# A change to a kernel

A Trainium2 kernel in Tile for eight cores. Each change is traced through the code before it is run; then its result is given, and at the end why.

## The inputs

From the reference program:

~~~python
D_MODEL = 1024
BATCH = 1
SEQ = 2048
DEPTH = 1
MIX_WIDTH = D_MODEL
HEAD_DIM = 64
RWKV_WIDTH = MIX_WIDTH // 2
ATTN_WIDTH = MIX_WIDTH - RWKV_WIDTH
RWKV_HEADS = RWKV_WIDTH // HEAD_DIM
ATTN_HEADS = ATTN_WIDTH // HEAD_DIM
DECAY_LORA = 64
AAA_LORA = 64
GATE_LORA = 128
DILATED_PAIRS = ((128, 1), (512, 4), (2048, 16))
ATTN_BLOCK = 128
D_FF = -(-8 * D_MODEL // (3 * 256)) * 256
NORM_EPS = 1e-6
GN_EPS = 64e-5
RWKV_SHIFT_COLS = 3 * RWKV_WIDTH + DECAY_LORA + AAA_LORA + GATE_LORA
IN_COLS = RWKV_SHIFT_COLS + 3 * ATTN_WIDTH
kernel_name = 'hybrid_rwkv7_dilated_attn'
_first_inputs = setup_float32
_narrow_inputs = setup_float32
~~~

The reference program's inputs, by name, type and shape, before any split over the cores:

~~~text
x: bfloat16 [1, 2048, 1024]
mix_norm_g: bfloat16 [1, 1024]
w_in: bfloat16 [1, 1024, 3328]
mu_shift: bfloat16 [1, 1792]
decay_w0: bfloat16 [1, 512]
decay_w2: bfloat16 [1, 64, 512]
iclr_a0: bfloat16 [1, 512]
iclr_a2: bfloat16 [1, 64, 512]
gate_g2: bfloat16 [1, 128, 512]
k_k: bfloat16 [1, 512]
k_a: bfloat16 [1, 512]
r_k: bfloat16 [1, 8, 64]
ln_x_w: bfloat16 [1, 512]
ln_x_b: bfloat16 [1, 512]
attn_out_g: bfloat16 [1, 512]
w_out: bfloat16 [1, 1024, 1024]
ffn_norm_g: bfloat16 [1, 1024]
w_gate: bfloat16 [1, 1024, 2816]
w_up: bfloat16 [1, 1024, 2816]
w_down: bfloat16 [1, 2816, 1024]
final_norm_g: bfloat16 [1024]
~~~

## The kernel

This version passes the check below. Parts that the changes do not touch are left out, as marked.

~~~python
import concourse.bass as bass
import concourse.tile as tile
from concourse import mybir
from concourse.libnrt import ArmIdentity, get_dma_mask_from_physical
FP = mybir.dt.float32
BF = mybir.dt.bfloat16
ACT = mybir.ActivationFunctionType
ALU = mybir.AluOpType
AX = mybir.AxisListType
P = 128
SEQ = 2048
D = 1024
DFF = 2816
NF = DFF // P
NT = SEQ // P
GROUPS = [list(range(8))]
DECAY_C = 0.6065306597126334
NEG = -1.0e30
NPRE = 3
def routes():
    arms = [ArmIdentity(k, n=512) for k in range(512)]
    place = {(a.node_id_4, a.logical): a.pa for a in arms}
    found = {}
    for a in arms:
        rank = a.logical % 8
        to = place[a.node_id_4, a.logical - rank]
        found[int(a)] = (rank, to, get_dma_mask_from_physical(a.pa.phys, to.phys))
    return found
# ... lines 29 to 43 left out
def kernel(tc, ins, outs):
    nc = tc.nc
    out = outs[0]
    V, S, G, T = nc.vector, nc.scalar, nc.gpsimd, nc.tensor
    pid = nc.sync.partition_id()
    def act(o, i, f, **kw):
        return S.activation(o, i, f, **kw)
    with tc.sbuf_pool(name="keep", bufs=1) as keep:
        def bank(shape=(P, 512), dt=FP, tag="p"):
            return psp.tile(list(shape), dt, tag=tag, bufs=banks[tag], name=tag)
        ident = keep.tile([P, P], BF, name="ident")
        G.memset(ident[:], 1.0)
        G.affine_select(ident[:], ident[:], [[1, P]], ALU.is_equal, 0.0, base=0, channel_multiplier=-1)
        eps6 = keep.tile([P, 1], FP, name="eps6")
        G.memset(eps6[:], 1e-6)
        usc = keep.tile([P, 1], FP, name="usc")
        G.memset(usc[:], 0.125)
        G.memset(usc[64:65, :], 1e-3)
        mhalf = keep.tile([P, 8], FP, name="mhalf")
        G.memset(mhalf[:], -0.5)
        ycat = keep.tile([P, 2, 8, 2, 64], BF, name="ycat")
        xo = keep.tile([P, 2, D], BF, name="xo")
        rc = [keep.tile([P, 8, P], BF, name=f"rc{m}") for m in range(2)]
        qT = keep.tile([P, SEQ], BF, name="qT")
        kT = keep.tile([P, SEQ], BF, name="kT")
        lx = keep.tile([P, 2, SEQ], BF, name="lx")
        PmB = [[keep.tile([P, 4, P], BF, name=f"PmB{g}{l}") for l in range(6)] for g in range(2)]
        wt_cm = tc.sbuf_pool(name="wts", bufs=1, side="right")
        wts = wt_cm.__enter__()
        wgs = [wts.tile([P, 8, 256], BF, name=f"wg{i}") for i in range(NPRE)]
        wus = [wts.tile([P, 8, 256], BF, name=f"wu{i}") for i in range(NPRE)]
# ... lines 75 to 78 left out
        rkT = mid2.tile([P, SEQ], BF, name="rkT")
        vvT = mid2.tile([P, SEQ], BF, name="vvT")
        lor, xg = lx[:, 0, :], lx[:, 1, :]
        bh = mid.tile([P, NT, 64], BF, name="bh")
        kh = mid.tile([P, NT, 64], BF, name="kh")
        qy = mid.tile([64, SEQ], BF, name="qy")
        Sst = mid.tile([64, NT, 64], BF, name="Sst")
        tgs = [mid.tile([P, 4, 4, P], BF, name=f"tg{g}") for g in range(4)]
        vv = mid.tile([P, NT, 193], BF, name="vv")
        vt, vc = vv[:, :, 0:64], vv[:, :, 64:128]
        va = [vv[:, :, 128:193]] + [mid.tile([P, NT, 65], BF, name=f"va{i}")[:] for i in (1, 2)]
        S32 = [mid.tile([64, 64], FP, name=f"S32{i}") for i in range(2)]
        bm4 = mid.tile([P, 4], BF, name="bm4")
        e32 = mid.tile([P, 32], BF, name="e32")
        Cv = mid.tile([P, 192], BF, name="Cv")
        Ck = mid.tile([P, 192], BF, name="Ck")
# ... lines 95 to 99 left out
        with tc.sbuf_pool(name="pa", bufs=1) as pa:
# ... lines 101 to 104 left out
            first = pa.tile([P, 8], BF, name="first")
            V.memset(first[:], 1.0)
            V.memset(first[:, 0:1], 0.0)
            xp = pa.tile([P, 8], BF, name="xp")
            nc.sync.dma_start(xp[:], xin[0, bass.ds((pid * 256 + 2047) % 2048, 1), :].rearrange("o (k p) -> p (o k)", p=P))
            pmask = pa.tile([P, 1], BF, name="pmask")
            nc.sync.dma_start(pmask[:], first[:, bass.ds(pid, 1)])
            g_mix = prm.tile([P, 8], BF, name="g_mix")
            nc.sync.dma_start(g_mix[:], ins["mix_norm_g"][0, :].rearrange("(k p) -> p k", p=P))
            w_in = pa.tile([P, 8, 640], BF, name="w_in")
            def load_w(dst, ncol, off):
                nc.sync.dma_start(
                    w_in[:, :, dst : dst + ncol],
                    wi[0, :, bass.ds(off, ncol)].rearrange("(k p) c -> p k c", p=P),
                )
            nc.sync.dma_start(w_in[:, :, 384:640], wi[0, :, 1536:1792].rearrange("(k p) c -> p k c", p=P))
            mu_b = prm.tile([P, 4], BF, name="mu_b")
# ... lines 122 to 130 left out
            bd = prm.tile([P, P], BF, name="bd")
# ... lines 132 to 134 left out
            g2 = prm.tile([P, 64], BF, name="g2")
            nc.sync.dma_start(g2[:], ins["gate_g2"][0])
            brow = prm.tile([P, 4, 2, 64], BF, name="brow")
# ... lines 138 to 140 left out
            hp = prm.tile([P, 5, 64], BF, name="hp")
# ... lines 142 to 146 left out
            lnw = prm.tile([P, 4], BF, name="lnw")
# ... lines 148 to 150 left out
            g_ffn = prm.tile([P, 8], BF, name="g_ffn")
            nc.sync.dma_start(g_ffn[:], ins["ffn_norm_g"][0, :].rearrange("(k p) -> p k", p=P))
            gfin = prm.tile([P, D], BF, name="gfin")
            nc.sync.dma_start(gfin[:], ins["final_norm_g"][:].partition_broadcast(P))
            hTo = pa.tile([P, 8, 257], BF, name="hTo")
            hT = pa.tile([P, 8, SEQ], BF, name="hT")
            ssq = pa.tile([P, 4], FP, name="ssq")
            rst = pa.tile([P, 3], FP, name="rst")
            junk = pa.tile([P, 3, D], BF, name="junk")
            gmf = prm.tile([P, 8], FP, name="gmf")
            ones_f = pa.tile([P, P], FP, name="ones_f")
# ... lines 162 to 168 left out
            m_incl = keep.tile([P, P], BF, name="m_incl")
            m_str = keep.tile([P, P], BF, name="m_str")
            m_suf = keep.tile([P, P], BF, name="m_suf")
            m_low = keep.tile([P, P], BF, name="m_low")
# ... lines 173 to 187 left out
            for m in range(2):
                dg = pa.tile([P, P], BF, name=f"dg{m}")
# ... lines 190 to 195 left out
            for d2 in range(4):
# ... lines 197 to 200 left out
                for d in range(2):
                    q = 2 * d2 + d
                    if d:
                        act(hTo[:, q, 1:257], pt[:, d, :], ACT.Copy, scale=gmf[:, q : q + 1])
                    else:
                        V.tensor_scalar(hTo[:, q, 1:257], pt[:, d, :], gmf[:, q : q + 1], None, ALU.mult)
                cc.remote_dma_broadcast_einops(hT[:, 2 * d2 : 2 * d2 + 2, :], hTo[:, 2 * d2 : 2 * d2 + 2, 1:257], remote_sem=recv[d2], repeat="R p d t -> S p d (R t)")
            rp = pa.tile([P, 1], FP, name="rp")
# ... lines 209 to 211 left out
            for b in (2, 4, 8, 16, 32, 64):
                m = keep.tile([P, P], BF, name=f"lvl{b}")
# ... lines 214 to 220 left out
            lvl1t = keep.tile([P, P], BF, name="lvl1t")
# ... lines 222 to 225 left out
            mb_q = keep.tile([P, 3, P], BF, name="mb_q")
# ... lines 227 to 230 left out
            mb_k = keep.tile([P, 2, P], BF, name="mb_k")
# ... lines 232 to 234 left out
            ones_b = keep.tile([P, P], BF, name="ones_b")
            G.memset(ones_b[:], 1.0)
            row0 = keep.tile([P, P], BF, name="row0")
# ... lines 238 to 245 left out
            V.tensor_copy(Cv[:, 0:64], ident[:, 0:64])
            V.tensor_copy(Cv[:, 128:192], ident[:, 64:128])
            V.memset(Cv[0:64, 64:128], -1.0 / 64)
            V.memset(Cv[64:128, 64:128], 0.0)
            V.tensor_tensor(Cv[:, 64:128], Cv[:, 64:128], ident[:, 0:64], ALU.add)
            V.tensor_copy(Ck[:, 0:128], ident[:])
            for t in tgs:
                V.memset(t[:, :, 0::2, :], 0.0)
            for i in range(3):
                V.memset(va[i][:, :, 64:65], 1.0)
            V.memset(Sst[:, 0, :], 0.0)
            V.memset(S32[0][:], 0.0)
            mu_f = prm.tile([P, 4], FP, name="mu_f")
            mu1 = prm.tile([P, 4], FP, name="mu1")
            V.tensor_copy(mu_f[:, 2:4], mu_b[:, 2:4])
            V.tensor_scalar(mu1[:, 2:4], mu_b[:, 2:4], -1.0, 1.0, ALU.mult, ALU.add)
            lo = pa.tile([P, 2, 256], BF, name="lo")
            for q in range(2):
                pl = bank([P, 257])
                for k in range(8):
                    T.matmul(pl[:], w_in[:, k, 384 + q * P : 512 + q * P], hTo[:, k, :], start=(k == 0), stop=(k == 7))
                tmp = pa.tile([P, 512], FP, tag="tmp", bufs=3, name="tmp")
                act(tmp[:, 0:256], pl[:, 1:257], ACT.Copy, scale=mu1[:, 2 + q : 3 + q])
                V.scalar_tensor_tensor(lo[:, q, :], pl[:, 0:256], mu_f[:, 2 + q : 3 + q], tmp[:, 0:256], ALU.mult, ALU.add)
            act(lo[0:64, 0, :], lo[0:64, 0, :], ACT.Tanh)
            act(lo[:, 1, :], lo[:, 1, :], ACT.Sigmoid)
            cc.remote_dma_broadcast_einops(lx[:], lo[:], remote_sem=recv[4], repeat="R p q t -> S p q (R t)")
            for d2 in range(4):
                cc.wait_inc(recv[d2], 16, acquire=[hT[:, 2 * d2 : 2 * d2 + 2, :]])
            cc.wait_inc(recv[4], 16, acquire=[lx[:]])
            cc_cm.__exit__(None, None, None)
            def after(t):
                G.memset(t, 0.0)
            for i in range(NPRE):
                after(wgs[i][:, 0, 0:1])
                after(wus[i][:, 0, 0:1])
            for t in (*PmB[0], *PmB[1]):
                G.tensor_copy(t[:], ident[:].unsqueeze(1).to_broadcast([P, 4, P]))
            man_cm.__exit__(None, None, None)
            def load_gu(t, name, i):
                nc.sync.dma_start(t[:], ins[name][0, :, i * 256 : (i + 1) * 256].rearrange("(k p) f -> p k f", p=P))
            for i in range(NPRE):
                load_gu(wgs[i], "w_gate", i)
                load_gu(wus[i], "w_up", i)
            for g in range(4):
                nc.sync.dma_start(xo[64 * (g % 2) : 64 * (g % 2) + 64, g // 2, :], xin[0, bass.ds(pid * 64 + g * 512, 64), :])
            V.tensor_copy(mu_f[:, 0:2], mu_b[:, 0:2])
            V.tensor_scalar(mu1[:, 0:2], mu_b[:, 0:2], -1.0, 1.0, ALU.mult, ALU.add)
            lnf = prm.tile([P, 4], FP, name="lnf")
            V.tensor_copy(lnf[0:64, 2:3], lnw[0:64, 2:3])
            V.tensor_copy(lnf[:, 3:4], lnw[:, 3:4])
            V.tensor_scalar(Ck[:, 128:192], ident[:, 64:128], lnf[:, 3:4], None, ALU.mult)
            gff = prm.tile([P, 8], FP, name="gff")
            V.tensor_copy(gff[:], g_ffn[:])
            last = pa.tile([P, 2], FP, name="last")
            V.memset(last[:], 0.0)
            order = [(2, g) for g in range(4)] + [(0, g) for g in range(4)] + [(1, g) for g in range(4)]
            pps = {}
            def proj(c, lo_, hi_):
                cg, g = c
                if c not in pps:
                    pps[c] = bank()
                for k in range(lo_, hi_):
                    T.matmul(pps[c][:], w_in[:, k, cg * P : (cg + 1) * P], hT[:, k, 512 * g : 512 * g + 512], start=(k == 0), stop=(k == 7))
            for d2 in range(3):
                for c in order[:7]:
                    proj(c, 2 * d2, 2 * d2 + 2)
            for n, c in enumerate(order):
                proj(c, 6 if n < 7 else 0, 8)
                pp = pps[c]
                cg, g = c
                ts = slice(512 * g, 512 * g + 512)
                if cg == 2:
                    act(qT[0:64, ts], pp[0:64, :], ACT.Copy, scale=0.125)
                    V.tensor_copy(kT[0:64, ts], pp[64:128, :])
                    continue
                dst = (rkT, vvT)[cg]
                tmp = pa.tile([P, 512], FP, tag="tmp", bufs=3, name="tmp")
                act(tmp[:], pp[:], ACT.Copy, scale=mu1[:, cg : cg + 1])
                V.scalar_tensor_tensor(dst[:, 512 * g + 1 : 512 * g + 512], pp[:, 0:511], mu_f[:, cg : cg + 1], tmp[:, 1:512], ALU.mult, ALU.add)
                V.scalar_tensor_tensor(dst[:, 512 * g : 512 * g + 1], last[:, cg : cg + 1], mu_f[:, cg : cg + 1], tmp[:, 0:1], ALU.mult, ALU.add)
                V.tensor_copy(last[:, cg : cg + 1], pp[:, 511:512])
        ps_cm.__exit__(None, None, None)
        banks = {"p": 3, "a": 3, "c": 1, "o": 1}
        ps_cm = tc.psum_pool(name="psb", bufs=1, reuse_waits="tile")
        psp = ps_cm.__enter__()
        def drive(*streams):
            live = [[s, w, 0.0] for s, w in streams]
            while live:
                cur = min(live, key=lambda e: e[2])
                try:
                    next(cur[0])
                    cur[2] += 1.0 / cur[1]
                except StopIteration:
                    live.remove(cur)
        def run(*gens):
            for gen in gens:
                yield from gen
        def weave(*gens):
            live = list(gens)
            while live:
                for gen in list(live):
                    try:
                        next(gen)
                    except StopIteration:
                        live.remove(gen)
                    else:
                        yield
        with tc.sbuf_pool(name="pb", bufs=1, reuse_waits="tile") as pb:
            pel_cm = tc.sbuf_pool(name="pelt", bufs=1, side="right", reuse_waits="tile")
            pel = pel_cm.__enter__()
            rk = pel.tile([P, NT, 192], BF, name="rk")
            sga = pel.tile([P, NT, P], BF, name="sga")
            bk4 = pb.tile([P, NT, 3, 64], BF, name="bk4")
            av = pb.tile([P, NT, 2, 64], BF, name="av")
            bv = pb.tile([P, NT, 64], FP, name="bv")
            gw = pb.tile([P, NT, 64], FP, name="gw")
            sqs = [pb.tile([P, 4, 65], FP, name=f"sqs{i}") for i in range(2)]
            for t in sqs:
                V.memset(t[:, :, 64:65], 64e-5)
            pC = pb.tile([64, 2, NT], FP, name="pC")
            negm = pb.tile([P, 3, NT], BF, name="negm")
            v4 = vvT[:].rearrange("p (n i r) -> p n r i", n=4, r=4)
            v16 = vvT[:].rearrange("p (i r) -> p r i", r=16)
            def bc(ap, n):
                return ap.unsqueeze(2).to_broadcast([P, n, 64])
            def hb(i, n):
                return hp[:, i, :].unsqueeze(1).to_broadcast([P, n, 64])
            def s_gates():
                for q in range(4):
                    pz = bank()
                    T.matmul(pz[:], row0[:], brow[:].rearrange("p a b c -> p (a b c)"), start=True, stop=False, skip_group_check=True)
                    for j in range(4):
                        t = 4 * q + j
                        T.matmul(pz[:, j * P : (j + 1) * P], lor[:, t * P : (t + 1) * P], bd[:], start=False, stop=(j == 3), skip_group_check=True)
                    act(sga[:, 4 * q : 4 * q + 4, :], pz[:].rearrange("p (a b) -> p a b", a=4), ACT.Sigmoid)
                    yield
                pc = bank([64, NT], FP)
                for t in range(NT):
                    T.matmul(pc[:, t : t + 1], sga[:, t, 0:64], ones_b[:, 0:1], start=(t == 0), stop=(t == NT - 1), skip_group_check=True)
                act(pC[:, 0, :], pc[:], ACT.Exp, scale=-DECAY_C)
                act(pC[:, 1, :], pc[:], ACT.Exp, scale=-0.5 * DECAY_C)
                yield
            def s_vbr():
                for br in (1, 2):
                    for h in range(2):
                        pv = bank([P, 8, P], BF, tag="a")
                        for j in range(8):
                            c = 8 * h + j
                            src = v4[:, c // 4, c % 4, :] if br == 1 else v16[:, c, :]
                            T.transpose(pv[:, j, :], src, ident[:])
                        act(va[br][:, 8 * h : 8 * h + 8, 0:64], pv[:, :, 64:128], ACT.Copy)
                        yield
            ksq = pel.tile([P, 2, NT], FP, name="ksq")
            def s_rk():
                for h in range(4):
                    hs = slice(4 * h, 4 * h + 4)
                    sc = pel.tile([P, 4, 64], BF, tag="sc", bufs=2, name="sc")
                    for u in range(2):
                        us = slice(4 * h + 2 * u, 4 * h + 2 * u + 2)
                        pr = bank([P, 2, 192])
                        for j in range(2):
                            t = 4 * h + 2 * u + j
                            T.matmul(pr[:, j, :], rkT[:, t * P : (t + 1) * P], Ck[:], start=(j == 0), stop=(j == 1), skip_group_check=True)
                        act(rk[:, us, :], pr[:], ACT.Copy)
                        act(sc[:, 2 * u : 2 * u + 2], pr[:, :, 128:192], ACT.Square)
                    V.reduce_sum(ksq[:, 0, hs], sc[:], AX.X)
                    if h % 2:
                        h2 = slice(4 * h - 4, 4 * h + 4)
                        V.tensor_scalar_max(ksq[:, 1, h2], ksq[:, 0, h2], 1e-24)
                        G.tensor_tensor(ksq[:, 1, h2], ksq[:, 1, h2], mhalf[:], ALU.pow)
                    yield
            def s_vv(h):
                for u in range(2):
                    us = slice(4 * h + 2 * u, 4 * h + 2 * u + 2)
                    pr = bank([P, 2, 192])
                    for j in range(2):
                        t = 4 * h + 2 * u + j
                        T.matmul(pr[:, j, :], vvT[:, t * P : (t + 1) * P], Cv[:], start=(j == 0), stop=(j == 1), skip_group_check=True)
                    act(vv[:, us, 0:192], pr[:], ACT.Copy)
                yield
            kps = {}
            def s_prep(h):
                H = 4
                hs = slice(H * h, H * h + H)
                def tl(nm, n=2):
                    return pel.tile([P, H, 64], BF, tag=nm, bufs=n, name=nm)
                et = [tl(f"e{i}") for i in range(3)] + [tl("e3", 4)]
                kn, kp, bn = tl("kn"), tl("kp", 4), tl("bn", 4)
                kps[h] = kp
                r3 = lambda a: a.rearrange("p (a b) -> p a b", a=H)
                r_ = rk[:, hs, 0:64]
                k_ = rk[:, hs, 64:128]
                a_ = sga[:, hs, 64:128]
                pi = bank()
                T.matmul(pi[:, 0:256], m_incl[:], sga[:, hs, 0:64], start=True, stop=True)
                T.matmul(pi[:, 256:512], m_str[:], sga[:, hs, 0:64], start=True, stop=True)
                act(et[1][:], r3(pi[:, 256:512]), ACT.Exp, scale=-DECAY_C)
                act(et[2][:], r3(pi[:, 0:256]), ACT.Exp, scale=DECAY_C)
                act(et[0][:], r3(pi[:, 0:256]), ACT.Exp, scale=-DECAY_C)
                yield
                V.scalar_tensor_tensor(kp[:], a_, 1.0, hb(1, H), ALU.subtract, ALU.mult)
                V.scalar_tensor_tensor(kp[:], kp[:], 1.0, k_, ALU.add, ALU.mult)
                V.tensor_mul(kn[:], rk[:, hs, 128:192], bc(ksq[:, 1, hs], H))
                V.scalar_tensor_tensor(bn[:], kn[:], -1.0, a_, ALU.mult, ALU.mult)
                V.tensor_mul(av[:, hs, 0, :], kn[:], et[1][:])
                V.tensor_mul(bk4[:, hs, 0, :], bn[:], et[2][:])
                V.tensor_mul(bk4[:, hs, 1, :], kp[:], et[2][:])
                V.tensor_mul(bk4[:, hs, 2, :], r_, et[0][:])
                yield
                pf = bank()
                T.matmul(pf[:, 0:256], m_suf[:], sga[:, hs, 0:64], start=True, stop=True)
                act(et[3][:], r3(pf[:, 0:256]), ACT.Exp, scale=-DECAY_C)
                G.tensor_mul(bh[:, hs, :], bn[:], et[3][:])
                G.tensor_mul(kh[:, hs, :], kp[:], et[3][:])
                yield
            def s_bonus(h):
                hs = slice(4 * h, 4 * h + 4)
                sc2 = pel.tile([P, 4, 64], BF, tag="sc2", bufs=4, name="sc2")
                st = pel.tile([P, 4], FP, tag="st", bufs=4, name="st")
                G.tensor_mul(sc2[:], rk[:, hs, 0:64], kps[h][:])
                G.tensor_mul(sc2[:], sc2[:], hb(2, 4))
                yield
                V.reduce_sum(st[:], sc2[:], AX.X)
                V.tensor_mul(bv[:, hs], vt[:, hs], bc(st[:], 4))
                G.tensor_tensor(bv[:, hs], bv[:, hs], hb(4, 4), ALU.add)
                pg = bank([P, 4, 64])
                for j in range(4):
                    t = 4 * h + j
                    T.matmul(pg[:, j, :], xg[:, t * P : (t + 1) * P], g2[:], start=(j == 0), stop=(j == 3), skip_group_check=True)
                V.tensor_mul(gw[:, hs], pg[:], hb(3, 4))
                V.tensor_mul(bv[:, hs], pg[:], bv[:, hs])
                yield
# ... lines 479 to 484 left out
            def s_max():
                for br in range(2):
                    for c2 in range(8):
                        pS = bank([P, 2, 256], tag="a")
                        for j in range(2):
                            c = 2 * c2 + j
                            if br == 0:
                                n, r, qv, kv = c, 0, q1[:, c, :], k1
                            else:
                                n, r, kv = c // 4, c % 4, k4
                                qv = q4[:, r, n * P : (n + 1) * P]
                            if n == 0:
                                for hf in range(2):
                                    T.matmul(pS[:, j, hf * P : (hf + 1) * P], ident[:], mb_q[:, 1, :], start=(j == 0 and hf == 0), stop=False, skip_group_check=True)
                                    T.matmul(pS[:, j, hf * P : (hf + 1) * P], qv, kv[:, r, 0:P], start=False, stop=True, skip_group_check=True)
                            else:
                                T.matmul(pS[:, j, :], ident[:], mb_q[:, 0:2, :].rearrange("p a b -> p (a b)"), start=(j == 0), stop=False, skip_group_check=True)
                                T.matmul(pS[:, j, :], qv, kv[:, r, (n - 1) * P : (n + 1) * P], start=False, stop=True, skip_group_check=True)
                        V.tensor_reduce(negm[:, br, 2 * c2 : 2 * c2 + 2], pS[:], AX.X, ALU.max, negate=True)
                        yield
                for c4 in range(4):
                    pS = bank([P, 4, P], tag="a")
                    for j in range(4):
                        r = 4 * c4 + j
                        T.matmul(pS[:, j, :], ident[:], mb_q[:, 1, :], start=(j == 0), stop=False, skip_group_check=True)
                        T.matmul(pS[:, j, :], q16[:, r, :], k16[:, r, :], start=False, stop=True, skip_group_check=True)
                    V.tensor_reduce(negm[:, 2, 4 * c4 : 4 * c4 + 4], pS[:], AX.X, ALU.max, negate=True)
                    yield
            def s_rows():
                dm = pb.tile([P, NT, 4], BF, name="dm")
                V.tensor_tensor(dm[:], negm[:, 2, :].unsqueeze(2).to_broadcast([P, NT, 4]), bm4[:].unsqueeze(1).to_broadcast([P, NT, 4]), ALU.mult)
                p2 = bank([4, 512], tag="a")
                for r in range(16):
                    T.matmul(p2[:].rearrange("p (i r) -> p r i", r=16)[:, r, :], dm[:, r, :], e32[:], start=(r == 0), stop=(r == 15), skip_group_check=True)
                row4 = pb.tile([4, 512], BF, name="row4")
                act(row4[:], p2[:], ACT.Copy)
                yield
                p0 = bank([4, 4, P], tag="a")
                p1 = bank([4, 512], tag="a")
                for j in range(4):
                    T.matmul(p0[:, j, :], negm[:, 0, :].rearrange("p (g j) -> p j g", j=4)[:, j, :], ident[:], start=(j == 0), stop=(j == 3), skip_group_check=True)
                    T.matmul(p1[:].rearrange("p (i r) -> p r i", r=4)[:, j, :], negm[:, 1, :].rearrange("p (g j) -> p j g", j=4)[:, j, :], ident[:], start=(j == 0), stop=(j == 3), skip_group_check=True)
                V.tensor_tensor(row4[:], p0[:].rearrange("p a b -> p (a b)"), row4[:], ALU.min)
                V.tensor_tensor(row4[:], p1[:], row4[:], ALU.min)
                nc.sync.dma_start(qT[64:65, :], row4[:])
                yield
            at = pb
            def s_exp():
                pe3, late = [], []
                for c4 in range(4):
                    pS = bank([P, 4, P], tag="a")
                    T.matmul(pS[:], ident[:], mb_k[:, 1, :].unsqueeze(1).to_broadcast([P, 4, P]), start=True, stop=False, skip_group_check=True)
                    for j in range(4):
                        r = 4 * c4 + j
                        T.matmul(pS[:, j, :], k16[:, r, :], q16[:, r, :], start=False, stop=(j == 3), skip_group_check=True)
                    pe = at.tile([P, 4, P], BF, name=f"pe3{c4}")
                    act(pe[:], pS[:], ACT.Exp)
                    pe3.append(pe)
                    yield
                for g in range(4):
                    pu = bank([65, 512], tag="a")
                    u4 = pu[:].rearrange("p (i r) -> p r i", r=4)
                    u16 = pu[:].rearrange("p (i r) -> p r i", r=16)
                    first = True
                    for br in range(2):
                        for prev in range(2):
                            if prev and br and g == 0:
                                continue
                            pS = bank([P, 4, P], tag="a")
                            lo = 1 if (prev and br == 0 and g == 0) else 0
                            T.matmul(pS[:], ident[:], mb_k[:, 0 if prev else 1, :].unsqueeze(1).to_broadcast([P, 4, P]), start=True, stop=False, skip_group_check=True)
                            for j in range(lo, 4):
                                if br == 0:
                                    qv, kv = q1[:, 4 * g + j, :], k1[:, 0, (4 * g + j - prev) * P : (4 * g + j - prev + 1) * P]
                                else:
                                    qv = q4[:, j, g * P : (g + 1) * P]
                                    kv = k4[:, j, (g - prev) * P : (g - prev + 1) * P]
                                T.matmul(pS[:, j, :], kv, qv, start=False, stop=(j == 3), skip_group_check=True)
                            pe = at.tile([P, 4, P], BF, tag="pe", bufs=3, name="pe")
                            act(pe[:, lo:, :], pS[:, lo:, :], ACT.Exp)
                            for fin_ in late:
                                next(fin_, None)
                            yield
                            for j in range(lo, 4):
                                vb = va[br][:, (4 * g + j - prev) if br == 0 else 4 * (g - prev) + j, :]
                                dst = pu[:, j * P : (j + 1) * P] if br == 0 else u4[:, j, :]
                                T.matmul(dst, vb, pe[:, j, :], start=first, stop=False, skip_group_check=True)
                                first = False
                    for r in range(16):
                        T.matmul(u16[:, r, :], va[2][:, r, :], pe3[r // 4][:, r % 4, 32 * g : 32 * g + 32], start=False, stop=(r == 15), skip_group_check=True)
                    uT = at.tile([65, 512], FP, tag="uT", bufs=2, name="uT")
                    act(uT[:], pu[:], ACT.Copy)
                    yield
                    late = [s_norm(g, uT)]
                for _ in late[0]:
                    yield
            def s_norm(g, uT):
                sq = at.tile([65, 512], BF, tag="sq", bufs=2, name="sq")
                act(sq[:], uT[:], ACT.Square, scale=usc[0:65, :])
                yield
                pq = bank([P, 4], tag="a")
                for j in range(4):
                    T.matmul(pq[:, j : j + 1], sq[:, j * P : (j + 1) * P], ones_b[0:65, 0:1], start=(j == 0), stop=(j == 3), skip_group_check=True)
                rn = at.tile([P, 4], FP, tag="rn", bufs=2, name="rn")
                V.tensor_copy(rn[:], pq[:])
                rb = at.tile([P, 4], BF, tag="rb", bufs=2, name="rb")
                G.tensor_tensor(rb[:], rn[:], mhalf[:, 0:4], ALU.pow)
                yield
                yield
                prs = bank([64, 4, P], tag="a")
                for j in range(4):
                    T.matmul(prs[:, j, :], rb[:, j : j + 1].to_broadcast([P, 64]), ident[:], start=(j == 0), stop=(j == 3), skip_group_check=True)
                V.scalar_tensor_tensor(ycat[64:128, g // 2, :, g % 2, :], uT[0:64, :].rearrange("p (s i) -> p s i", i=64), lnf[0:64, 2:3], prs[:].rearrange("p a (h i) -> p (a h) i", i=64), ALU.mult, ALU.mult)
                yield
            lb = lambda m: m[:].unsqueeze(1).to_broadcast([P, 4, P])
            lbi = lambda m: m[:].bitcast(mybir.dt.uint16).unsqueeze(1).to_broadcast([P, 4, P])
            tts, Ts, Xs, Ys, WUs, Mts = {}, {}, {}, {}, {}, {}
            def s_mat(g):
                tg = tgs[g]
                for u in range(2):
                    pt = bank([64, 2, 4, P], BF)
                    for j in range(2):
                        t = 4 * g + 2 * u + j
                        T.transpose(pt[:, j, 0, :], av[:, t, 0, :], ident[:])
                        for q in range(3):
                            T.transpose(pt[:, j, [2, 3, 1][q], :], bk4[:, t, q, :], ident[:])
                    cl = pb.tile([64, 2, 4, P], BF, tag="cl", bufs=2, name="cl")
                    act(cl[:, 0], pt[:, 0], ACT.Copy)
                    V.tensor_copy(cl[:, 1], pt[:, 1])
                    yield
                    for j in range(2):
                        pM = bank([P, 4, P])
                        ar = cl[:, j, 0:2, :].rearrange("p a b -> p (a b)")
                        T.matmul(pM[:, 0:2, :], cl[:, j, 2, :], ar, start=True, stop=False, skip_group_check=True)
                        T.matmul(pM[:, 2:4, :], cl[:, j, 3, :], ar, start=False, stop=True, skip_group_check=True)
                        tt = tg[:, 2 * u + j]
                        tts[4 * g + 2 * u + j] = tt
                        V.copy_predicated(tt[:, 0::2, :], m_low[:].bitcast(mybir.dt.uint16).unsqueeze(1).to_broadcast([P, 2, P]), pM[:, 0::2, :])
                        act(tt[:, 1::2, :], pM[:, 1::2, :], ACT.Copy)
                        G.affine_select(tt[:, 1::2, :], tt[:, 1::2, :], [[0, 2], [1, P]], ALU.is_ge, 0.0, base=0, channel_multiplier=-1)
                        yield
                Y = pb.tile([P, 4, P], BF, tag=f"Y{g % 2}", bufs=2, name="Y")
                V.tensor_tensor(Y[:], tg[:, :, 0, :], lb(lvl1t), ALU.mult)
                V.tensor_tensor(Y[:], Y[:], lb(ident), ALU.add)
                pX = bank([P, 4, P], BF)
                for j in range(4):
                    T.transpose(pX[:, j, :], Y[:, j, :], ident[:])
                X = pb.tile([P, 4, P], BF, tag=f"X{g % 2}", bufs=2, name="X")
                act(X[:], pX[:], ACT.Copy)
                Xs[g], Ys[g] = X, Y
                yield
                pA = bank([P, 4, 64])
                for j in range(4):
                    t = 4 * g + j
                    T.matmul(pA[:, j, :], tts[t][:, 2, :], vc[:, t, :], start=(j == 0), stop=(j == 3), skip_group_check=True)
                act(av[:, 4 * g : 4 * g + 4, 1, :], pA[:], ACT.Copy)
                yield
            def s_inv(g):
                X, Y = Xs[g], Ys[g]
                for l, b in enumerate((2, 4, 8, 16, 32, 64)):
                    pP = bank([P, 4, P])
                    for j in range(4):
                        T.matmul(pP[:, j, :], tts[4 * g + j][:, 0, :], X[:, j, :], start=(j == 0), stop=(j == 3), skip_group_check=True)
                    Pm = PmB[g % 2][l]
                    V.copy_predicated(Pm[:], lbi(lvl[b]), pP[:])
                    yield
                    pY = bank([P, 4, P])
                    for j in range(4):
                        T.matmul(pY[:, j, :], Pm[:, j, :], Y[:, j, :], start=(j == 0), stop=(j == 3), skip_group_check=True)
                    if b != 64:
                        pX = bank([P, 4, P])
                        Xn = pb.tile([P, 4, P], BF, tag=f"X{g % 2}", bufs=2, name="Xn")
                        for j in range(4):
                            T.matmul(pX[:, j, :], Y[:, j, :], Pm[:, j, :], start=(j == 0), stop=(j == 3), skip_group_check=True)
                        if g % 2:
                            act(Xn[:], pX[:], ACT.Copy)
                        else:
                            V.tensor_copy(Xn[:], pX[:])
                    Yn = pb.tile([P, 4, P], BF, tag=f"Y{g % 2}", bufs=2, name="Yn")
                    act(Yn[:], pY[:], ACT.Copy)
                    X, Y = Xn, Yn
                    yield
                pW = bank([P, 4, P])
                for j in range(4):
                    T.matmul(pW[:, j, :], Y[:, j, :], av[:, 4 * g + j].rearrange("p a b -> p (a b)"), start=(j == 0), stop=(j == 3), skip_group_check=True)
                WU = pb.tile([P, 4, P], BF, tag="WU", bufs=4, name="WU")
                act(WU[:], pW[:], ACT.Copy)
                WUs[g] = WU
                yield
                pMt = bank([64, 4, 64])
                for j in range(4):
                    T.matmul(pMt[:, j, :], WU[:, j, 0:64], bh[:, 4 * g + j, :], start=(j == 0), stop=(j == 3), skip_group_check=True)
                Mt = pb.tile([64, 4, 64], BF, tag="Mt", bufs=4, name="Mt")
                act(Mt[:], pMt[:], ACT.Copy)
                Mts[g] = Mt
                yield
                pQ = bank([64, 4, P])
                for j in range(4):
                    t = 4 * g + j
                    T.matmul(pQ[:, j, :], WU[:, j, 0:64], tts[t][:, 1, :], start=(j == 0), stop=False, skip_group_check=True)
                    T.matmul(pQ[:, j, :], bk4[:, t, 2, :], ident[:], start=False, stop=(j == 3), skip_group_check=True)
                act(qy[:, 512 * g : 512 * g + 512], pQ[:].rearrange("p a b -> p (a b)"), ACT.Copy)
                yield
            def s_chain(g):
                WU, Mt = WUs[g], Mts[g]
                pN = bank([64, 4, 64], tag="c")
                for j in range(4):
                    t = 4 * g + j
                    T.matmul(pN[:, j, :], bh[:, t, :], WU[:, j, 64:128], start=(j == 0), stop=False, skip_group_check=True)
                    T.matmul(pN[:, j, :], kh[:, t, :], vc[:, t, :], start=False, stop=False, skip_group_check=True)
                yield
                for j in range(4):
                    t = 4 * g + j
                    if t == NT - 1:
                        break
                    T.matmul(pN[:, j, :], Mt[:, j, :], Sst[:, t, :], start=False, stop=True, skip_group_check=True)
                    so, sn = S32[t % 2], S32[(t + 1) % 2]
                    V.scalar_tensor_tensor(sn[:], so[:], pC[:, 0, t : t + 1], pN[:, j, :], ALU.mult, ALU.add)
                    V.tensor_scalar(Sst[:, t + 1, :], sn[:], pC[:, 1, t + 1 : t + 2], None, ALU.mult)
                    yield
            def s_out(g):
                WU = WUs[g]
                tag = "o" if g < 2 else "a"
                pO = bank([P, 4, 64], tag=tag)
                for j in range(4):
                    t = 4 * g + j
                    T.matmul(pO[:, j, :], tts[t][:, 1, :], WU[:, j, 64:128], start=(j == 0), stop=False, skip_group_check=True)
                    T.matmul(pO[:, j, :], tts[t][:, 3, :], vc[:, t, :], start=False, stop=False, skip_group_check=True)
                    T.matmul(pO[:, j, :], qy[:, t * P : (t + 1) * P], Sst[:, t, :], start=False, stop=(j == 3), skip_group_check=True)
                hs = slice(4 * g, 4 * g + 4)
                sqy = sqs[g % 2]
                act(sqy[:, :, 0:64], pO[:], ACT.Square, scale=0.125)
                rn = at.tile([P, 4], FP, tag="rno", bufs=2, name="rn")
                V.reduce_sum(rn[:], sqy[:], AX.X)
                G.tensor_tensor(rn[:], rn[:], mhalf[:, 0:4], ALU.pow)
                t1 = at.tile([P, 4, 64], FP, tag="t1", bufs=2, name="t1")
                V.tensor_mul(t1[:], pO[:], gw[:, hs])
                yield
                yv = at.tile([P, 4, 64], BF, tag="yv", bufs=2, name="yv")
                V.tensor_mul(t1[:], t1[:], bc(rn[:], 4))
                V.tensor_tensor(yv[:], t1[:], bv[:, hs], ALU.add)
                yield
                pt = bank([64, 4, P], BF, tag=tag)
                for j in range(4):
                    T.transpose(pt[:, j, :], yv[:, j, :], ident[:])
                act(ycat[0:64, g // 2, :, g % 2, :], pt[:].rearrange("p a (h i) -> p (a h) i", i=64), ACT.Copy)
                yield
            main = run(
                weave(s_gates(), s_rk()), s_prep(0), s_prep(1), s_vv(0), weave(s_mat(0), s_prep(2)), s_vv(1), weave(s_mat(1), s_prep(3)),
                weave(s_inv(0), s_inv(1), run(s_vv(2), s_mat(2), s_vv(3), s_mat(3), s_bonus(0), s_bonus(1))),
                weave(s_inv(2), s_inv(3), run(s_chain(0), weave(s_chain(1), s_bonus(2), s_bonus(3)), s_out(0))),
                weave(s_chain(2), s_out(1)),
            )
            side = run(s_max(), s_vbr(), s_rows(), s_exp())
            drive((main, 3.0), (side, 1.0))
            pel_cm.__exit__(None, None, None)
            mid2_cm.__exit__(None, None, None)
            wo_cm = tc.sbuf_pool(name="wo", bufs=1, side="right", reuse_waits="tile")
            wop = wo_cm.__enter__()
            w_out = wop.tile([P, 8, D], BF, name="w_out")
            wo = ins["w_out"][0]
            nc.sync.dma_start(w_out[0:64, :, :], wo[0:512, :].rearrange("(r c) d -> c r d", c=64))
            nc.sync.dma_start(w_out[64:128, :, :], wo[512:1024, :].rearrange("(r c) d -> c r d", c=64))
            x2 = lx[:].rearrange("p a b -> p (a b)").bitcast(FP).rearrange("p (m d) -> p m d", m=2)
            x2b = qT[:].rearrange("p (m d) -> p m d", m=2)
            h2 = kT[:].rearrange("p (k t) -> p k t", k=8)
            aTs = [PmB[q][l] for q in range(2) for l in range(6)]
            aT = lambda f, c: aTs[f // 2][:].rearrange("p a b -> p (a b)")[:, (f % 2) * 256 + c.start : (f % 2) * 256 + c.stop]
            ss = wop.tile([P, 8], FP, name="ss")
            def rstd(dst, src):
                V.tensor_scalar(dst, src, 1.0 / D, 1e-6, ALU.mult, ALU.add)
                G.tensor_tensor(dst, dst, mhalf[:, 0:1], ALU.pow)
            def s_wout(m):
                for n in range(2):
                    po = bank()
                    for r in range(8):
                        T.matmul(po[:], rc[m][:, r, :], w_out[:, r, n * 512 : (n + 1) * 512], start=(r == 0), stop=(r == 7))
                        if r == 3:
                            yield
                    ns = slice(n * 512, (n + 1) * 512)
                    V.tensor_tensor(x2[:, m, ns], po[:], xo[:, m, ns], ALU.add)
                    jk = wop.tile([P, 512], BF, tag="jk", bufs=2, name="jk")
                    act(jk[:], x2[:, m, ns], ACT.Square, accum_out=ss[:, 4 * m + n : 4 * m + n + 1])
                    V.tensor_copy(x2b[:, m, ns], x2[:, m, ns])
                    yield
                sm, sr = ss[:, 4 * m + 2 : 4 * m + 3], ss[:, 4 * m + 3 : 4 * m + 4]
                V.tensor_tensor(sm, ss[:, 4 * m : 4 * m + 1], ss[:, 4 * m + 1 : 4 * m + 2], ALU.add)
                rstd(sr, sm)
                dg = wop.tile([P, P], BF, name=f"dgc{m}")
                V.tensor_scalar(dg[:], ident[:], sr, None, ALU.mult)
                yield
                for k4_ in range(2):
                    pt = bank([P, 4, P])
                    for k in range(4):
                        T.matmul(pt[:, k, :], x2b[:, m, (4 * k4_ + k) * P : (4 * k4_ + k + 1) * P], dg[:], start=(k == 0), stop=(k == 3), skip_group_check=True)
                    for k in range(4):
                        kk_ = 4 * k4_ + k
                        dst = h2[:, kk_, m * P : (m + 1) * P]
                        if k % 2:
                            act(dst, pt[:, k, :], ACT.Copy, scale=gff[:, kk_ : kk_ + 1])
                        else:
                            V.tensor_scalar(dst, pt[:, k, :], gff[:, kk_ : kk_ + 1], None, ALU.mult)
                    yield
            def s_ffn(fs, c):
                n = c.stop - c.start
                for f in fs:
                    pf = bank([P, 2, n])
                    for q, w in enumerate((wgs, wus)):
                        for k in range(8):
                            T.matmul(pf[:, q, :], w[f // 2][:, k, (f % 2) * P : (f % 2 + 1) * P], h2[:, k, c], start=(k == 0 and q == 0), stop=(k == 7), skip_group_check=True)
                    sl = wop.tile([P, 256], BF, tag="sl", bufs=3, name="sl")
                    act(sl[:, 0:n], pf[:, 0, :], ACT.Silu)
                    V.tensor_tensor(aT(f, c), pf[:, 1, :], sl[:, 0:n], ALU.mult)
                    yield
            cc_cm = tc.collective(replica_groups=GROUPS, shared_outs=[rc[0][:], rc[1][:]], sems=2)
            cc = cc_cm.__enter__()
            def a2a(m):
                inc = cc.remote_dma_broadcast_einops(rc[m][:], ycat[:, m].rearrange("p s g i -> p s (g i)"), remote_sem=cc.sems[m], rearrange="R P S F -> S P R F")
                cc.wait_inc(cc.sems[m], inc, acquire=[rc[m][:]])
            man_cm = tc.manual_schedule(engines={mybir.EngineType.Pool})
            man_cm.__enter__()
            a2a(0)
            hand_cm = tc.manual_schedule(engines={mybir.EngineType.Pool, mybir.EngineType.PE, mybir.EngineType.DVE, mybir.EngineType.Activation})
            hand_cm.__enter__()
            c3, o2, o3, w0 = s_chain(3), s_out(2), s_out(3), s_wout(0)
            f0 = s_ffn(range(2 * NPRE), slice(0, P))
            fcut = 2 * NPRE - 2
            for gen in (c3, c3, o2, w0, c3, o2, w0, c3, o2, o3, w0, w0, o3, o3):
                next(gen, None)
            a2a(1)
            for _ in w0:
                pass
            for _ in range(fcut):
                next(f0)
            cc_cm.__exit__(None, None, None)
        mid_cm.__exit__(None, None, None)
        ps_cm.__exit__(None, None, None)
        banks = {"p": 8}
        ps_cm = tc.psum_pool(name="psc", bufs=1, reuse_waits="tile")
        psp = ps_cm.__enter__()
        with tc.sbuf_pool(name="pc", bufs=1, reuse_waits="tile") as pcp:
            junk = pcp.tile([P, D], BF, name="junkc")
            ob = pcp.tile([P, 2, D], BF, name="ob")
            for i in range(NPRE, NF // 2):
                for lst, name in ((wgs, "w_gate"), (wus, "w_up")):
                    t = pcp.tile([P, 8, 256], BF, name=f"{name}{i}")
# ... lines 831 to 834 left out
            for f in range(NF // 2):
                t = pcp.tile([P, 2, D], BF, name=f"wd{f}")
# ... lines 837 to 840 left out
            for _ in range(5):
                next(w1)
            for _ in run(f0, w1):
                pass
            hand_cm.__exit__(None, None, None)
            man_cm.__exit__(None, None, None)
            for _ in run(s_ffn(range(2 * NPRE), slice(P, 256)), s_ffn(range(2 * NPRE, NF), slice(0, 256))):
                pass
            wo_cm.__exit__(None, None, None)
            wt_cm.__exit__(None, None, None)
            route = routes()
            with tc.sbuf_pool(name="fin", bufs=1, side="right", reuse_waits="tile") as fin:
                every = [[fin.tile([P, 4, D], BF, name=f"every{m}{h}") for h in range(2)] for m in range(2)]
# ... lines 854 to 856 left out
                x2g = fin.tile([P, 2, D], BF, name="x2g")
                s2 = fin.tile([P, 2, 4], FP, name="s2")
# ... lines 859 to 891 left out
~~~

## The check

Each version is built for the chip and then run in the instruction-level simulator with its race detector on. The run must end, and the outputs must be finite and agree with the reference within bounds. A version can fail by a data race, a semaphore race, a deadlock, NaN or inf, wrong values, a read of memory that it has not written, or a refusal by the build. The simulator fills memory that was never written with NaN and refuses most reads of bytes that still belong to an earlier tile. Tile gives a tile its slot at its first write; tiles of one tag take their slots in the order in which the code first writes them, while other ready work may be reordered; a deadlock over slots is found when the kernel is built.

## Change 1, to the kernel above

~~~diff
--- before.py
+++ after.py
@@ -330,6 +330,9 @@
         ps_cm = tc.psum_pool(name="psb", bufs=1, reuse_waits="tile")
         psp = ps_cm.__enter__()
         def drive(*streams):
+            for _ in mix(*streams):
+                pass
+        def mix(*streams):
             live = [[s, w, 0.0] for s, w in streams]
             while live:
                 cur = min(live, key=lambda e: e[2])
@@ -338,6 +341,8 @@
                     cur[2] += 1.0 / cur[1]
                 except StopIteration:
                     live.remove(cur)
+                else:
+                    yield
         def run(*gens):
             for gen in gens:
                 yield from gen
@@ -623,13 +628,13 @@
                         act(tt[:, 1::2, :], pM[:, 1::2, :], ACT.Copy)
                         G.affine_select(tt[:, 1::2, :], tt[:, 1::2, :], [[0, 2], [1, P]], ALU.is_ge, 0.0, base=0, channel_multiplier=-1)
                         yield
-                Y = pb.tile([P, 4, P], BF, tag=f"Y{g % 2}", bufs=2, name="Y")
+                Y = pb.tile([P, 4, P], BF, tag=f"Y{g}", bufs=2, name="Y")
                 V.tensor_tensor(Y[:], tg[:, :, 0, :], lb(lvl1t), ALU.mult)
                 V.tensor_tensor(Y[:], Y[:], lb(ident), ALU.add)
                 pX = bank([P, 4, P], BF)
                 for j in range(4):
                     T.transpose(pX[:, j, :], Y[:, j, :], ident[:])
-                X = pb.tile([P, 4, P], BF, tag=f"X{g % 2}", bufs=2, name="X")
+                X = pb.tile([P, 4, P], BF, tag=f"X{g}", bufs=2, name="X")
                 act(X[:], pX[:], ACT.Copy)
                 Xs[g], Ys[g] = X, Y
                 yield
@@ -653,14 +658,14 @@
                         T.matmul(pY[:, j, :], Pm[:, j, :], Y[:, j, :], start=(j == 0), stop=(j == 3), skip_group_check=True)
                     if b != 64:
                         pX = bank([P, 4, P])
-                        Xn = pb.tile([P, 4, P], BF, tag=f"X{g % 2}", bufs=2, name="Xn")
+                        Xn = pb.tile([P, 4, P], BF, tag=f"X{g}", bufs=2, name="Xn")
                         for j in range(4):
                             T.matmul(pX[:, j, :], Y[:, j, :], Pm[:, j, :], start=(j == 0), stop=(j == 3), skip_group_check=True)
                         if g % 2:
                             act(Xn[:], pX[:], ACT.Copy)
                         else:
                             V.tensor_copy(Xn[:], pX[:])
-                    Yn = pb.tile([P, 4, P], BF, tag=f"Y{g % 2}", bufs=2, name="Yn")
+                    Yn = pb.tile([P, 4, P], BF, tag=f"Y{g}", bufs=2, name="Yn")
                     act(Yn[:], pY[:], ACT.Copy)
                     X, Y = Xn, Yn
                     yield
@@ -731,8 +736,11 @@
                 yield
             main = run(
                 weave(s_gates(), s_rk()), s_prep(0), s_prep(1), s_vv(0), weave(s_mat(0), s_prep(2)), s_vv(1), weave(s_mat(1), s_prep(3)),
-                weave(s_inv(0), s_inv(1), run(s_vv(2), s_mat(2), s_vv(3), s_mat(3), s_bonus(0), s_bonus(1))),
-                weave(s_inv(2), s_inv(3), run(s_chain(0), weave(s_chain(1), s_bonus(2), s_bonus(3)), s_out(0))),
+                mix(
+                    (run(s_inv(0), s_bonus(0), s_bonus(1), s_bonus(2), s_bonus(3)), 1.0),
+                    (run(s_inv(1), s_chain(0), weave(s_chain(1), s_out(0))), 1.0),
+                    (run(s_vv(2), s_mat(2), s_vv(3), s_mat(3), weave(s_inv(2), s_inv(3))), 2.0),
+                ),
                 weave(s_chain(2), s_out(1)),
             )
             side = run(s_max(), s_vbr(), s_rows(), s_exp())
~~~

### Trace

**1. The hunks.**
- `drive` becomes a loop over a new generator `mix`, which keeps the old weighted pick and yields after each successful `next`.
- `s_mat`: tags of `Y` and `X` go from `g % 2` to `g`, with `bufs=2`, [P,4,P] BF (1024 B each).
- `s_inv`: the same tag change for `Xn` and `Yn`. `PmB[g % 2][l]` is not renamed.
- `main`: the two middle weaves become one `mix` of three streams with weights 1, 1, 2. Code order changes for users of `PmB`, `Sst`, `S32`, `qy`, `gw`, `bv`, `vv` and PSUM tags p, c, o.

**2. `mix` and `drive`.** Does `drive` call a name not yet bound? `mix` is a sibling definition, bound before `drive((main, 3.0), (side, 1.0))` executes. The `else: yield` follows the counter update, and a finished stream is removed without a yield. Ties go to the first stream, as before. A nested `mix` inside `run` yields once per inner step.

**3. Step counts.**
- `s_inv`: 6 levels of 2, then WU, Mt, qy: 15. `s_mat`: 2×3+2 = 8. `s_vv` 1, `s_bonus` 2, `s_chain` 5, `s_out` 3.
- Stream A: 15+8 = 23 steps. Stream B: 15+5+8 = 28. Stream C: 1+8+1+8+30 = 48, at 0.5 time units each.
- The sum is 99, equal to the old 52+47, so the side stream's pace relative to the whole is unchanged.

**4. `PmB`.** Can group 2 overwrite `PmB[0][l]` between group 0's `copy_predicated` and its reads one yield later?
- `s_inv(0)` writes level l at time 2l and reads it at 2l+1.
- Stream C spends 18 steps (9 units) on `s_vv`/`s_mat`. `s_inv(2)` then gets every second step, one per unit, so it writes level l at 9+2l.
- First: write at 9 against read at 1. Middle, l=3: 15 against 7. Last, l=5: 19 against 11.
- Groups 1 and 3 have the same gap, half a unit later. The old readers always come first in code, so Tile orders the write-after-read.
- The unwritten lanes keep the preset identity, because both groups use the same `lbi(lvl[b])` mask at a level. No overlap here.

**5. X and Y slots.** Group g takes `X` from `s_mat(g)`, then five `Xn`; and `Y`, then six `Yn`.
- At a level, `pP` reads X; `pY` and `pX` read Y; then Xn and Yn are written.
- First trip: X in slot 0, Xn in slot 1. Second: slot 0 again, after level 0's `pP` read the old X. Last: Yn of level 64 reuses the slot of the Y two earlier, whose readers are done.
- Every releasing access precedes the next first write in code. Groups 2 and 3 can hold their X and Y while groups 0 and 1 finish, since the tags are separate.

**6. Dictionaries and data of the moved generators.**
- `s_chain(0)` starts at B's step 16 (time 15). `WUs[0]` and `Mts[0]` are set at A's steps 13 and 14, and `qy` at step 15 (time 14).
- `s_chain(1)` needs `WUs[1]`, made earlier in the same stream. It starts at step 21, after chain 0's last step wrote `Sst[:, 4, :]`.
- `s_out(0)` starts at step 22 (time 21). It reads `Sst` 0..3 (chain 0), `qy[:, 0:512]`, and `gw`, `bv` from `s_bonus(0)`, whose second step is A's step 17 (time 16).
- `s_bonus(2)` and `s_bonus(3)` read `vt`. `s_vv(2)` is at time 0 and `s_vv(3)`, C's step 10, at 4.5; these bonuses start at times 19 and 21. `kps[2]`, `kps[3]` come from preps before the mix, in `kp` with four slots.
- `s_inv(2)` needs `Xs[2]`, `tts[8..11]` and `av[..., 1, :]`: `s_mat(2)` ends well before.
- `s_chain(2)` follows the mix, so `S32` parity runs t=0,1,2,… in order.

**7. Side stream.** `s_exp` reads `va[0]`, a part of `vv` that `s_vv` writes. Could it now come first? Main has 39 steps before the mix; C's step 10 is roughly main step 58. The side stream needs 20+4+2+4 = 30 steps before its first `va[0]` group, or about main step 90. `s_vv(3)` is earlier than before.

**8. PSUM.**
- Tag p, three banks: in the regrouped streams each tile is written and evacuated within one generator step; at most `pY` and `pX` are open together.
- Tag c, one bank: chain 0's `pN` is last read at its fourth trip, before chain 1's first matmul.
- Tag o, one bank: `pO` is read by `Square` and the `t1` multiply before the `pt` transposes; `s_out(1)` comes later. `pN` stays open across yields, but in its own bank, so another group's `start=True` cannot clear its bits; the Trainium skill's PSUM page says the clear covers one whole bank.
- No cycle over banks appears, because each first write follows the previous holder's last access in code.

**9. Space.** Growth is 8192 B: four more tags × two slots × 1024. The total is tight, so bytes per partition, padded to 32:
- keep 45920; wts 24576; mid2 8192; mid 38336; prm 4384.
- pel: rk 6144, sga 4096, ksq 128, sc 1024, e0–e2 3072, e3 2048, kn 1024, kp 2048, bn 2048, sc2 2048, st 128 = 23808.
- pb: bk4 6144, av/bv/gw 12288, sqs 2112, pC 128, negm 96, dm 128, row4 1024, pe3 4096, pe 3072, uT 4096, sq 2048, rn/rb 128, cl 4096, X/Y 16384, WU 4096, Mt 2048, rno 64, t1 2048, yv 1024 = 65120.
- Sum 210336, against about 208 KiB, the usable size in the Trainium skill's SBUF page. About 2,500 B remain.

Could left-out tiles use those? The unchanged tail gives a bound: keep 45920, wts 24576, prm 4384, `wop` 20512, eight further up/gate pairs 65536, eleven `wd` tiles 45056, `junkc` and `ob` 6144 make 212128 together if all are live. That leaves at most about 700 B of unseen keep or prm tiles. Even with them, the new phase is at about 211,000. Only unseen `mid` or `pb` tiles could break it; lines 75–78, 95–99 and 479–484 are left out.

**10. Neighbours and operands.** No new instruction form appears. The removed weaves carried no explicit waits; Tile derives dependencies from access history. Pool's `affine_select` and the bonus multiplies only change places, on SBUF data.

**11. Weighing.** The riskiest access is `V.copy_predicated(Pm[:], lbi(lvl[b]), pP[:])` by groups 2 and 3 on shared `PmB`; the 18 stream-C steps of `run(s_vv(2), s_mat(2), s_vv(3), s_mat(3), …)` keep them eight units behind the old readers. The space margin is the remaining doubt. The forecast is that the version passes.

Verdict before the run: it passes the check (chance of passing: 87 in 100).

### Result

The version passed the check.

## Why change 1 passed

A near version deadlocked:

~~~text
concourse.bass_interp.DeadlockException: Deadlock detected!
Tile c_1820 (needed by I-1821, InstMatmult from kernel.py::698) is waiting for a slot of tag 'c' (without tag= or offset=, a tile's tag is its name) of pool 'psb' (bufs=1); all of that tag's slots are held by c_1789.
If the tiles on a line above must be live at the same time, raise bufs= for their tag or give some of them another tag.
Core 0, ins I-1822, InstMatmult from kernel.py::699 deadlocked waiting for instruction I-1821, InstMatmult from kernel.py::698 to start in instruction I-1822
[cut]
~~~

From that version to this one:

~~~diff
--- before.py
+++ after.py
@@ -738,7 +738,7 @@
                 weave(s_gates(), s_rk()), s_prep(0), s_prep(1), s_vv(0), weave(s_mat(0), s_prep(2)), s_vv(1), weave(s_mat(1), s_prep(3)),
                 mix(
-                    (run(s_inv(0), s_chain(0), s_bonus(2)), 1.0),
-                    (run(s_inv(1), weave(s_chain(1), s_bonus(3)), s_out(0)), 1.0),
-                    (run(s_vv(2), s_mat(2), s_vv(3), s_mat(3), mix((s_inv(2), 1.0), (s_inv(3), 1.0), (run(s_bonus(0), s_bonus(1)), 0.5))), 2.0),
+                    (run(s_inv(0), s_bonus(0), s_bonus(1), s_bonus(2), s_bonus(3)), 1.0),
+                    (run(s_inv(1), s_chain(0), weave(s_chain(1), s_out(0))), 1.0),
+                    (run(s_vv(2), s_mat(2), s_vv(3), s_mat(3), weave(s_inv(2), s_inv(3))), 2.0),
                 ),
                 weave(s_chain(2), s_out(1)),
~~~

The weakest place is PSUM tag `c`: `banks = {"p": 3, "a": 3, "c": 1, "o": 1}` gives it one slot. Each `s_chain` holds its `pN` from its first matmul, through several yields, to the last `V.scalar_tensor_tensor` that reads `pN[:, j, :]`. The trips of all groups also share `S32` and `Sst`, so the trips of two chains must not interleave in code order.

This version puts both in one stream, `run(s_inv(1), s_chain(0), weave(s_chain(1), s_out(0)))`. The fourth trip of chain 0 has read its bank before the first matmul of chain 1 is written.

The near version had `s_chain(0)` in stream one and `s_chain(1)` in stream two. Each starts at time 15 after 15 `s_inv` steps, so chain 1's `pN` was first written after chain 0's first step and before its trips. The message names the tag: "c_1820 (needed by I-1821, InstMatmult ...)" waits while "all of that tag's slots are held by c_1789". The message names no group, but in the printed code only `s_chain` asks for tag `c`, and chains 0 and 1 are the only two that overlap, with chain 0's first write coming first; so c_1789 is chain 0's `pN`. Chain 0's last trips stand behind chain 1's trip for t=4 in code order and write `S32[1]` and `Sst[:, 4, :]`, which that trip writes or reads, so they wait for it while it waits for the bank.

The rule is the one the check section states, and the message agrees with it: tiles of one tag get slots in code order of first writes. In the near order chain 1 would also read `Sst[:, 4, :]` before chain 0 writes it (not run).

On a chip. No chip run of this version is shown, and a pass in the simulator leaves that open.

The trace in hindsight. The forecast was right. Step 8 decided it: `pN` of chain 0 is "last read at its fourth trip, before chain 1's first matmul". The space sum (210336 B) and the step counts (23, 28, 48) recount as written.

At least three steps hold a false phrase. Step 4 gives groups 1 and 3 "the same gap, half a unit later"; group 1 runs at the same times as group 0 and only group 3 is half a unit later than group 2, so their gap is 8.5 units against 8, and the order stands. Step 6 says `s_out(0)` reads "`Sst` 0..3 (chain 0)"; chain 0 writes 1 to 4, and entry 0 comes from `V.memset(Sst[:, 0, :], 0.0)`. Step 9 says "Only unseen `mid` or `pb` tiles could break it"; unseen `pel` or `mid2` tiles could too, since both pools close before the tail that gave the bound.

Step 9's doubt rested on left-out lines; the pass settles that the pools fit. Step 11 put `PmB` first, while the near run broke on tag `c`.

To carry over. When generators are regrouped into concurrent streams, check each tag with one slot whose tile lives across a `yield`: where the last reads of the tile holding the slot depend on work that waits for the next tile, as in the near version through `S32` and `Sst`, the next first write of that tag must follow those reads in code order.
